# A change to a kernel

A Trainium2 kernel in Tile. Each change is traced through the code before it is run; then its result is given, and at the end why.

## The inputs

From the reference program:

~~~python
D_MODEL = 1024
BATCH = 1
SEQ = 4096
DEPTH = 1
MIX_WIDTH = D_MODEL
GLA_HEADS = 4
GLA_WIDTH = MIX_WIDTH // 2
GLA_DV = GLA_WIDTH // GLA_HEADS
GLA_DK = GLA_DV // 2
GLA_QK = GLA_HEADS * GLA_DK
GLA_GATE_RANK = 16
GLA_GATE_NORM = 16.0
GDN_HEADS = 4
GDN_WIDTH = MIX_WIDTH - GLA_WIDTH
GDN_DK = GDN_WIDTH // GDN_HEADS
GDN_DV = GDN_DK
CONV_WIDTH = 4
CHUNK = 64
LN_EPS = 1e-5
RMS_EPS = 1e-6
ALPHA = (2.0 * DEPTH) ** 0.25
BETA_INIT = (8.0 * DEPTH) ** -0.25
IN_SIZES = (
    GLA_QK,
    GLA_QK,
    GLA_WIDTH,
    GLA_GATE_RANK,
    GLA_WIDTH,
    3 * GDN_WIDTH,
    GDN_HEADS,
    GDN_HEADS,
    GDN_WIDTH,
)
IN_COLS = sum(IN_SIZES)
kernel_name = 'hymba_gla_gdn_deepnorm_adaln'
_first_inputs = setup_inputs
_narrow_inputs = setup_inputs
~~~

The reference program's inputs, by name, type and shape:

~~~text
x: float32 [1, 4096, 1024]
c: float32 [1, 1024]
w_ada: float32 [1, 1024, 3072]
b_ada: float32 [1, 3072]
w_in: float32 [1, 1024, 3608]
gla_w_gate_up: float32 [1, 16, 256]
gla_b_gate: float32 [1, 256]
gla_norm_w: float32 [1, 128]
gdn_conv_w: float32 [1, 4, 1536]
gdn_a_log: float32 [1, 4]
gdn_dt_bias: float32 [1, 4]
gdn_norm_w: float32 [1, 128]
w_out: float32 [1, 1024, 1024]
ln_w: float32 [1, 1024]
ln_b: float32 [1, 1024]
~~~

## The kernel

This version passes the check below. Parts that the changes do not touch are left out, as marked.

~~~python
import math
from contextlib import ExitStack
import numpy as np
import concourse.bass as bass
import concourse.bacc as _bacc
import concourse.tile as _tile
from concourse import mybir
from concourse.masks import make_identity
from concourse._compat import with_exitstack
from concourse.bass_utils import run_bass_kernel_spmd as _run
F32 = mybir.dt.float32
F32R = mybir.dt.float32r
AF = mybir.ActivationFunctionType
ALU = mybir.AluOpType
PSUM = bass.MemoryType.PSUM
DRAM = bass.MemoryType.DRAM
P = 128
D = 1024
KT = D // P
TB = 512
ALPHA = 2.0 ** 0.25
RMS_EPS = 1e-6
LN_EPS = 1e-5
@with_exitstack
def tile_hybrid(ctx, tc, xp, x, c, wada, bada, w_gla, w_vl, w_gdn, w_out, wup, bgate,
                gla_nw, convw, a_log, dt_bias, gdn_nw, ln_w, ln_b, out):
    nc = tc.nc
    T = out.shape[0]
    NB = T // TB
    NCH = T // P
    mul, add, sub = ALU.mult, ALU.add, ALU.subtract
    ysp = nc.dram_tensor("y_spill", (NB, 4, P, 2, TB), F32).ap()
    hsp = nc.dram_tensor("h_spill", (NB, KT, P, 2, TB), F32).ap()
    dsp = nc.dram_tensor("d_spill", (2, NB, 8 * P), F32).ap()
    wsp = nc.dram_tensor("w_spill", (2, 4, P, 2, D), F32).ap()
    lrsp = nc.dram_tensor("lr_spill", (NB, 80, TB), F32).ap()
    usp = nc.dram_tensor("u_spill", (2, NB, 4, 8, 32, 32), F32).ap()
    rsp = nc.dram_tensor("r_spill", (2, NB, 4, 8, 32, 32), F32).ap()
    const = ctx.enter_context(tc.tile_pool(name="const", bufs=1))
    wpool = ctx.enter_context(tc.tile_pool(name="wpool", bufs=8))
    lnp = ctx.enter_context(tc.tile_pool(name="lnp", bufs=2))
    hpool = ctx.enter_context(tc.tile_pool(name="hpool", bufs=9))
    xpool = ctx.enter_context(tc.tile_pool(name="xpool", bufs=3))
    banks = {}
    def share_banks(ph, n):
        banks["proj"] = ph.enter_context(tc.tile_pool(name="pproj", bufs=n, space=PSUM))
        banks["work"] = ph.enter_context(tc.tile_pool(name="pwork", bufs=8 - n, space=PSUM))
    def proj_psum():
        return banks["proj"].tile([P, TB], F32, name="pp", tag="pp")
    def work_psum():
        return banks["work"].tile([P, TB], F32, name="pw", tag="pw")
    def tt(out, a, b, op):
        nc.vector.tensor_tensor(out=out, in0=a, in1=b, op=op)
    def stt(out, a, s, b, op0, op1):
        nc.vector.scalar_tensor_tensor(out=out, in0=a, scalar=s, in1=b, op0=op0, op1=op1)
    last_table = [None]
    def keep_after(ins, other, reason):
        tc.add_manual_dep(ins.ins, other.ins.name,
                          mybir.DependencyInfo(mybir.DependencyClass.NoSync, mybir.DependencyReason.DATA),
                          reason=reason)
    def in_order(ins):
        if last_table[0] is not None:
            keep_after(ins, last_table[0], "table order")
        last_table[0] = ins
    last_mm, side_after = [None], [None]
    def pe(ins):
        if side_after[0] is not None:
            keep_after(ins, side_after[0], "woven order")
        else:
            last_mm[0] = ins
    def mm(out, lhsT, rhs, start, stop):
        pe(nc.tensor.matmul(out, lhsT=lhsT, rhs=rhs, start=start, stop=stop))
    def transpose(out, in_, identity):
        pe(nc.tensor.transpose(out, in_=in_, identity=identity))
    def act(out, in_, func, **kw):
        ins = nc.scalar.activation(out=out, in_=in_, func=func, **kw)
        if func in (AF.Exp, AF.Ln, AF.Silu):
            in_order(ins)
    def load_table():
        in_order(nc.scalar.preload_act_table_set("natural_log_exp_and_others"))
    def load_silu():
        in_order(nc.scalar.preload_act_table_set("silu_and_others"))
    def copy_a(out, in_):
        nc.scalar.copy(out=out, in_=in_)
    ident = const.tile([P, P], F32, name="ident")
    make_identity(nc, ident)
    onecol = const.tile([P, 1], F32, name="onecol")
    nc.gpsimd.memset(onecol, 1.0)
    zerocol = const.tile([P, 1], F32, name="zerocol")
    nc.gpsimd.memset(zerocol, 0.0)
    lnepscol = const.tile([P, 1], F32, name="lnepscol")
    nc.gpsimd.memset(lnepscol, LN_EPS)
    half, minus_half = (const.tile([P, 8], F32, name=n) for n in ("half", "minus_half"))
    nc.gpsimd.memset(half, 0.5)
    nc.gpsimd.memset(minus_half, -0.5)
    grow = const.tile([P, D], F32, name="grow")
    def load_const(ap, shape, name):
        t = const.tile(shape, F32, name=name)
        nc.sync.dma_start(out=t, in_=ap)
        return t
    bada_sb = load_const(bada, [P, 24], "bada_sb")
    modc = const.tile([P, 24], F32, name="modc")
    def mod_col(cb, wt, j, k):
        t = 8 * j + k
        mc = modc[:, t:t + 1]
        nc.vector.scalar_tensor_tensor(out=wt, in0=wt, scalar=1.0, in1=cb, op0=mul, op1=mul, accum_out=mc)
        stt(mc, mc, 0.0 if j == 0 else 1.0, bada_sb[:, t:t + 1], add, add)
    def load_small():
        return (load_const(bgate, [P, 2], "bgate_sb"),
                load_const(gla_nw, [P, 1], "gnw"), load_const(gdn_nw, [P, 1], "dnw"),
                load_const(convw, [P, 12, 4], "convw_sb"),
                load_const(a_log.to_broadcast([P, 4]), [P, 4], "alog_sb"),
                load_const(dt_bias.to_broadcast([P, 4]), [P, 4], "dtb_sb"))
    def prep_w(src, scale=None):
        raw = xpool.tile([P, 1024], F32, name="raw", tag="x")
        nc.sync.dma_start(out=raw, in_=src)
        w = wpool.tile([P, 2, 1024], F32R, name="w", tag="w")
        if scale is None:
            copy_a(w[:, 0], raw)
            tt(w[:, 1], raw, w[:, 0].bitcast(F32), sub)
        else:
            act(w[:, 0], raw, AF.Copy, scale=scale)
            stt(w[:, 1], raw, scale, w[:, 0].bitcast(F32), mul, sub)
        return w
    def raw_out(i):
        raw = xpool.tile([P, 1024], F32, name="wo_raw", tag="x")
        nc.sync.dma_start(out=raw, in_=w_out[i // 4, i % 4])
        return raw
    def keep_out(i, raw):
        raw3 = raw.rearrange("p (k n) -> p k n", k=2)
        tt(raw3, raw3, grow[:, (i // 4) * TB:(i // 4) * TB + TB].unsqueeze(1).to_broadcast([P, 2, TB]), mul)
        hi = xpool.tile([P, 1024], F32R, name="wo_hi", tag="x")
        copy_a(hi, raw)
        lo = xpool.tile([P, 1024], F32R, name="wo_lo", tag="x")
        tt(lo, raw, hi.bitcast(F32), sub)
        nc.sync.dma_start(out=wsp[i // 4, i % 4][:, 0], in_=hi.bitcast(F32))
        nc.sync.dma_start(out=wsp[i // 4, i % 4][:, 1], in_=lo.bitcast(F32))
    def load_out(hf, i):
        w = wpool.tile([P, 2, 1024], F32R, name="w", tag="w")
        nc.sync.dma_start(out=w.bitcast(F32), in_=wsp[hf, i])
        return w
    def pair(pool):
        return pool.tile([P, 2, TB], F32R, name="h", tag="h")
    def halves(pool):
        def room(k):
            t = pair(pool)
            return t[:, 0], t[:, 1]
        return room
    def split(src, room):
        hi, lo = room
        copy_a(hi, src)
        tt(lo, src, hi.bitcast(F32), sub)
        return hi, lo
    def mod_split(xt, k):
        j = k % 2
        nc.vector.tensor_scalar(out=xt[:, j], in0=xt[:, j], scalar1=modc[:, 8 + k:9 + k],
                                scalar2=modc[:, k:k + 1], op0=mul, op1=add)
        t = pair(hpool)
        return split(xt[:, j], (t[:, 0], t[:, 1])), t
    def keep_h(b, tiles):
        for k, t in enumerate(tiles):
            nc.sync.dma_start(out=hsp[b, k], in_=t.bitcast(F32))
    def make_h(b):
        h, tiles = [], []
        for kk in range(4):
            xt = xpool.tile([P, 2, TB], F32, name="xt", tag="x")
            nc.sync.dma_start(out=xt, in_=xp[b, kk])
            for j in range(2):
                parts, t = mod_split(xt, 2 * kk + j)
                h.append(parts)
                tiles.append(t)
        keep_h(b, tiles)
        return h
    def load_h(b):
        h = []
        for k in range(KT):
            t = pair(hpool)
            nc.sync.dma_start(out=t.bitcast(F32), in_=hsp[b, k])
            h.append((t[:, 0], t[:, 1]))
        return h
    def mm3(ps, lhs, rhs, first, last):
        mm(ps, lhsT=lhs[0], rhs=rhs[0], start=first, stop=False)
        mm(ps, lhsT=lhs[0], rhs=rhs[1], start=False, stop=False)
        mm(ps, lhsT=lhs[1], rhs=rhs[0], start=False, stop=last)
    def proj_k(ps, w, h, k):
        cs = slice(k * P, (k + 1) * P)
        mm3(ps, (w[:, 0, cs], w[:, 1, cs]), h[k], k == 0, k == KT - 1)
    def weave(side, main):
        busy = True
        last_mm[0] = None
        while True:
            side_after[0] = last_mm[0] if busy else None
            n = next(side, None)
            side_after[0] = None
            if n is None:
                break
            for _ in range(n):
                busy = busy and next(main, main) is not main
        for _ in main:
            pass
    def power(pool, x, e, name):
        y = pool.tile([P, 8], F32, name=name, tag=name)
        nc.gpsimd.tensor_tensor(out=y, in0=x, in1=e, op=ALU.pow)
        return y
    abt = const.tile([P, NCH, 8], F32, name="abt")
    NC2 = 2 * NCH
    def gtile(name, dt=F32):
        return const.tile([P, 2, NC2], dt, name=name)
    beta, dmid, dneg, ed, edl, een = (gtile(n) for n in ("beta", "dmid", "dneg", "ed", "edl", "een"))
    def gate_scalars():
        tmp4 = xpool.tile([P, 8, P], F32, name="tmp4", tag="x")
        mle = tmp4[:, 0]
        nc.gpsimd.memset(mle, 1.0)
        nc.gpsimd.affine_select(out=mle, in_=mle, compare_op=ALU.is_ge, fill=0.0, base=0,
                                pattern=[[1, P]], channel_multiplier=-1)
        def v4(x):
            return x.rearrange("p q (n h) -> p n q h", h=2)
        def tmp(i):
            return tmp4[:, i, 0:2 * NC2].rearrange("p (q n) -> p q n", q=2)
        a_ = tmp(1)
        dtb4 = dtb_sb.rearrange("p (q h) -> p q h", q=2)
        ab_a = abt[:, :, 0:4].rearrange("p n (q h) -> p n q h", q=2)
        ab_b = abt[:, :, 4:8].rearrange("p n (q h) -> p n q h", q=2)
        tt(v4(a_), ab_a, dtb4.unsqueeze(1).to_broadcast([P, NCH, 2, 2]), add)
        sp = tmp(2)
        load_table()
        act(sp, a_, AF.Abs)
        act(sp, sp, AF.Exp, scale=-1.0)
        act(sp, sp, AF.Ln, bias=onecol)
        stt(sp.rearrange("p q n -> p (q n)"), a_.rearrange("p q n -> p (q n)"), 0.0,
            sp.rearrange("p q n -> p (q n)"), ALU.max, add)
        nega = tmp4[:, 4, 0:4]
        act(nega, alog_sb, AF.Exp)
        nc.vector.tensor_scalar_mul(out=nega, in0=nega, scalar1=-1.0)
        g_ = tmp(3)
        tt(v4(g_), v4(sp), nega.rearrange("p (q h) -> p q h", q=2).unsqueeze(1).to_broadcast([P, NCH, 2, 2]), mul)
        nc.vector.tensor_copy(out=v4(beta), in_=ab_b)
        act(beta, beta, AF.Exp, scale=-1.0)
        nc.vector.tensor_scalar_add(out=beta, in0=beta, scalar1=1.0)
        nc.vector.reciprocal(out=beta, in_=beta)
        gf = g_.rearrange("p q n -> p (q n)")
        pd = work_psum()
        mm(pd[:, 0:2 * NC2], lhsT=mle, rhs=gf, start=True, stop=True)
        act(ed.rearrange("p q n -> p (q n)"), pd[:, 0:2 * NC2], AF.Exp)
        pl = work_psum()
        mm(pl[:, 0:2 * NC2], lhsT=onecol.to_broadcast([P, P]), rhs=gf, start=True, stop=True)
        act(edl.rearrange("p q n -> p (q n)"), pl[:, 0:2 * NC2], AF.Exp)
        mgt = tmp4[:, 6]
        nc.vector.tensor_scalar(out=mgt, in0=mle, scalar1=-1.0, scalar2=1.0, op0=mul, op1=add)
        pn = work_psum()
        mm(pn[:, 0:2 * NC2], lhsT=mgt, rhs=gf, start=True, stop=True)
        act(een.rearrange("p q n -> p (q n)"), pn[:, 0:2 * NC2], AF.Exp)
        nc.vector.tensor_scalar_add(out=mle[0:P // 2], in0=mle[0:P // 2], scalar1=-1.0)
        pm = work_psum()
        mm(pm[:, 0:2 * NC2], lhsT=mle, rhs=gf, start=True, stop=True)
        nc.vector.tensor_copy(out=dmid.rearrange("p q n -> p (q n)"), in_=pm[:, 0:2 * NC2])
        nc.vector.tensor_scalar_mul(out=dneg, in0=dmid, scalar1=-1.0)
        pt = work_psum()
        transpose(pt[:, 0:P], in_=dmid.rearrange("p q n -> p (q n)"), identity=ident)
        rows = tmp4[:, 5]
        copy_a(rows, pt[:, 0:P])
        nc.sync.dma_start(out=dsp.rearrange("t b (n c) -> (t b n) c", c=P), in_=rows)
    with ExitStack() as ph:
        share_banks(ph, 3)
        gp = ph.enter_context(tc.tile_pool(name="gla", bufs=1))
        gp2 = ph.enter_context(tc.tile_pool(name="gla2", bufs=2))
        cb = gp.tile([P, D], F32, name="cb")
        nc.sync.dma_start(out=cb, in_=c.to_broadcast([P, D]))
        m64 = gp.tile([P, 64], F32, name="m64")
        nc.gpsimd.memset(m64, 1.0)
# ... lines 271 to 274 left out
        rmask = gp.tile([P, TB], F32, name="rmask")
        nc.gpsimd.memset(rmask, 1.0)
        nc.gpsimd.memset(rmask.rearrange("p (n c) -> p n c", c=64)[:, :, 0:1], 0.0)
        wvl = gp.tile([P, 2, KT, 280], F32R, name="wvl")
        def prep_wvl(i):
            raw = gp.tile([P, D], F32, name="raw", tag="o")[:, 0:560].rearrange("p (k n) -> p k n", k=2)
            nc.sync.dma_start(out=raw, in_=w_vl[:, 2 * i:2 * i + 2])
            copy_a(wvl[:, 0, 2 * i:2 * i + 2], raw)
            nc.gpsimd.tensor_tensor(out=wvl[:, 1, 2 * i:2 * i + 2], in0=raw,
                                    in1=wvl[:, 0, 2 * i:2 * i + 2].bitcast(F32), op=sub)
        w80 = gp.tile([80, 256], F32R, name="w80")
        lrt = gp.tile([P, 4, 80], F32R, name="lrt")
        nc.gpsimd.memset(lrt.bitcast(F32), 0.0)
        def prep_up():
            raw = xpool.tile([P, D], F32, name="raw", tag="x")[0:80, 0:256]
            nc.gpsimd.memset(raw, 0.0)
            for r in range(3):
                nc.sync.dma_start(out=raw[32 * r:32 * r + 16], in_=wup)
            nc.vector.tensor_copy(out=w80, in_=raw)
            tt(w80[32:64], raw[32:64], w80[32:64].bitcast(F32), sub)
        def v_out(t, b, VS, g, ps):
            copy_a(VS[0:64, g, 0, :], ps[0:64, 0:256])
            copy_a(VS[64:128, g, 1, :], ps[64:128, 0:256])
            if t == 0:
                lr2 = lrt[:, g, 0:64].rearrange("p (r c) -> p r c", r=2)[:, :, 0:16]
                nc.vector.tensor_copy(out=lr2, in_=ps[:, 256:272].unsqueeze(1).to_broadcast([P, 2, 16]))
                tt(lrt[:, g, 64:80], ps[:, 256:272], lrt[:, g, 0:16].bitcast(F32), sub)
                nc.vector.tensor_copy(out=abt[:, 4 * b + g, :], in_=ps[:, 272:280])
        def lr_rows(t, b):
            lr = gp.tile([80, TB], F32R, name="lr", tag="lr")
            if t == 0:
                pt = work_psum()
                for g in range(4):
                    transpose(pt[0:80, g * P:(g + 1) * P], in_=lrt[:, g].bitcast(F32), identity=ident)
                copy_a(lr, pt[0:80])
            else:
                raw = gp.tile([P, TB], F32, name="lr_raw", tag="la")[0:80]
                nc.sync.dma_start(out=raw, in_=lrsp[b])
                copy_a(lr, raw)
            return lr
        def decays(t, lr):
            z = work_psum()
            mm(z, lhsT=w80[:, t * P:(t + 1) * P], rhs=lr, start=True, stop=True)
            la = gp.tile([P, TB], F32, name="la", tag="la")
            act(la, z, AF.Abs, bias=bgate_sb[:, t:t + 1])
            mz = gp.tile([P, TB], F32, name="mz", tag="mz")
            nc.vector.tensor_scalar(out=mz, in0=z, scalar1=bgate_sb[:, t:t + 1], scalar2=0.0,
                                    op0=add, op1=ALU.min)
            load_table()
            act(la, la, AF.Exp, scale=-1.0)
            act(la, la, AF.Ln, bias=onecol)
            tt(mz, mz, la, sub)
            bc = gp.tile([P, TB], F32, name="bc", tag="bc")
            nc.vector.tensor_tensor_scan(out=bc, data0=rmask, data1=mz, initial=0.0, op0=mul, op1=add)
            bc3 = bc.rearrange("p (n c) -> p n c", c=64)
            e2 = gp.tile([P, 8, 64], F32, name="e2", tag="e2")
            tt(e2, bc3, bc3[:, :, 31:32].to_broadcast([P, 8, 64]), sub)
            e1 = gp.tile([P, 8, 64], F32, name="e1", tag="la")
            act(e1, e2, AF.Exp, scale=1.0 / 16)
            e3 = gp.tile([P, 4, 2, 64], F32, name="e3", tag="e3")
            act(e3.rearrange("p g r c -> p (g r c)"), bc, AF.Exp, scale=1.0 / 16)
            act(e2, e2, AF.Exp, scale=-1.0 / 16)
            e4 = gp.tile([P, 8, 64], F32, name="e4", tag="e4")
            tt(e4, bc3[:, :, 63:64].to_broadcast([P, 8, 64]), bc3, sub)
            act(e4, e4, AF.Exp, scale=1.0 / 16)
            return e1, e2, e3, e4
        def from_q(qp, W, e1, e3):
# ... lines 342 to 356 left out
        def scale_k(kp, e2, e4):
            tt(e2, kp.rearrange("p (n c) -> p n c", c=64), e2, mul)
            tt(e4, kp.rearrange("p (n c) -> p n c", c=64), e4, mul)
            return e2, e4
        def from_k(kt_, kh, qt, W):
# ... lines 362 to 368 left out
            khf = kh.rearrange("p n c -> p (n c)")
            pt = work_psum()
            for g in range(4):
                transpose(pt[:, g * P:(g + 1) * P], in_=khf[:, g * P:(g + 1) * P], identity=ident)
            pt4 = pt.rearrange("p (g h c) -> p g h c", g=4, h=2)
            copy_a(W[0:64, :, 0, :, 0:64], pt4[0:64])
            copy_a(W[64:128, :, 1, :, 64:128], pt4[64:128])
            mb = m64.unsqueeze(1).to_broadcast([P, 4, 64])
            for hh in range(2):
                tt(W[0:64, :, 0, hh, 64:128], pas[hh][0:64, 0:4], mb[0:64], mul)
                tt(W[64:128, :, 1, hh, 0:64], pas[hh][64:128, 0:4], mb[64:128], mul)
        def values(t, b, wv, h, VS):
            nw = 256 if t else 280
            vps = [proj_psum() for _ in range(2)]
            for k in range(KT):
                for j in range(2):
                    values_k(vps[j][:, 0:nw], wv, h, k, j)
                yield
            for j in range(2):
                v_out(t, b, VS, j, vps[j])
            for g in range(2, 4):
                ps = proj_psum()
                for k in range(KT):
                    values_k(ps[:, 0:nw], wv, h, k, g)
                    if k % 2:
                        yield
                v_out(t, b, VS, g, ps)
        def values_k(ps, wv, h, k, g):
            ts_ = slice(g * P, (g + 1) * P)
            mm3(ps, (h[k][0][:, ts_], h[k][1][:, ts_]), (wv(0, k), wv(1, k)), k == 0, k == KT - 1)
        def chunks(W, VS, VS_next, o, ss):
            for n in range(8):
                g, r = n // 2, n % 2
                pm = work_psum()
                for hh in range(2):
                    mm(pm[:, hh * P:(hh + 1) * P], lhsT=W[:, g, r, hh, :],
                                     rhs=VS[:, g, r, hh * P:(hh + 1) * P], start=True, stop=True)
                if r == 0:
                    nc.vector.tensor_copy(out=VS[0:64, g, 1, :], in_=pm[0:64, 0:256])
                    copy_a(o[64:128, g, :], pm[64:128, 0:256])
                else:
                    if g < 3:
                        nc.vector.tensor_copy(out=VS[64:128, g + 1, 0, :], in_=pm[64:128, 0:256])
                    elif VS_next is not None:
                        nc.vector.tensor_copy(out=VS_next[64:128, 0, 0, :], in_=pm[64:128, 0:256])
                    copy_a(o[0:64, g, :], pm[0:64, 0:256])
                    sq = gp2.tile([P, 2, P], F32, name="sq", tag="sq")
                    o2 = o[:, g].rearrange("p (h v) -> p h v", h=2)
                    nc.gpsimd.tensor_tensor(out=sq, in0=o2, in1=o2, op=mul)
                    nc.vector.tensor_reduce(out=ss[:, 2 * g:2 * g + 2], in_=sq, op=add, axis=mybir.AxisListType.X)
                yield 2
        def finish(b, t, o, ss, sg):
            o8 = o.rearrange("p g (h v) -> p (g h) v", h=2)
            nc.vector.tensor_scalar(out=ss, in0=ss, scalar1=1.0 / P, scalar2=RMS_EPS, op0=mul, op1=add)
            rs = power(gp2, ss, minus_half, "rs")
            tt(o8, o8, rs.unsqueeze(2).to_broadcast([P, 8, P]), mul)
            yield 10
            for hh in range(2):
                po = work_psum()
                for g in range(4):
                    transpose(po[:, g * P:(g + 1) * P], in_=o8[:, 2 * g + hh], identity=ident)
                yield 1
                po4 = po.rearrange("p (g r c) -> p g r c", g=4, r=2)
                sg4 = sg[:, hh].rearrange("p (g r c) -> p g r c", g=4, r=2)
                for r in range(2):
                    stt(sg4[:, :, r, :], po4[:, :, 1 - r, :], gnw, sg4[:, :, r, :], mul, mul)
            nc.sync.dma_start(out=ysp[b, t], in_=sg)
        def weights():
            v = [prep_w(w_gla[8 + s]) for s in range(2)]
            return (lambda p, k: v[k // 4][:, p, (k % 4) * 256:(k % 4) * 256 + 256], prep_w(w_gla[6], scale=0.125),
                    prep_w(w_gla[7]), [prep_w(w_gla[10 + s]) for s in range(2)])
        small = []
        def first_block():
            h, tiles, wt = [], [], {}
            ps = [proj_psum() for _ in range(3)] + [work_psum() for _ in range(8 - 3)]
            xt = None
            for k in range(KT):
                mt = gp2.tile([P, 2, D], F32, name="mt", tag=("W", "VS")[k % 2])
                nc.sync.dma_start(out=mt, in_=wada[0:16].rearrange("(j k) p d -> k p j d", j=2)[k])
                if k % 2 == 0:
                    xt = xpool.tile([P, 2, TB], F32, name="xt", tag="x")
                    nc.sync.dma_start(out=xt, in_=xp[0, k // 2])
                    prep_wvl(k // 2)
                for j in range(2):
                    mod_col(cb, mt[:, j], j, k)
                if k in (0, 1):
                    wt[2 + k] = prep_w(w_gla[4 + k])
                if k == 2:
                    wt[0] = prep_w(w_gla[0], scale=0.125)
                    small.extend(load_small())
                if k == 3:
                    wt[1] = prep_w(w_gla[1])
                    prep_up()
                parts, t = mod_split(xt, k)
                h.append(parts)
                tiles.append(t)
            keep_h(0, tiles)
            for k in range(KT):
                for g in range(4):
                    values_k(ps[g][:, 0:280], wvl0, h, k, g)
                for i in range(4):
                    proj_k(ps[4 + i], wt[i], h, k)
            return h, wt, ps
        def wvl0(p, k):
            return wvl[:, p, k]
        def last_gates():
            for k in range(KT):
                wt = xpool.tile([P, D], F32, name="wt", tag="x")
                nc.sync.dma_start(out=wt, in_=wada[16 + k])
                mod_col(cb, wt, 2, k)
            for hf in range(2):
                pg = work_psum()
                for k in range(4):
                    kk = 16 + 4 * hf + k
                    mm(pg[:, k * P:(k + 1) * P], lhsT=modc[:, kk:kk + 1].to_broadcast([P, P]),
                                     rhs=ident, start=True, stop=True)
                copy_a(grow[:, hf * TB:(hf + 1) * TB], pg)
        def block(t, b, h, W, VS, sg, first):
            ahead = (t, b) == (1, NB - 1)
            if ahead:
                ws.extend(prep_w(w_gdn[i]) for i in range(2))
            if first is None:
                yield from values(t, b, wv, h, VS)
                if ahead:
                    ws.extend(prep_w(w_gdn[i]) for i in range(2, 4))
            else:
                for g in range(4):
                    v_out(t, b, VS, g, first[g])
            lr = lr_rows(t, b)
            e1, e2, e3, e4 = decays(t, lr)
            load_silu()
            pq, pk = (proj_psum(), proj_psum()) if first is None else first[4:6]
            if first is None:
                for k in range(KT):
                    proj_k(pq, wq, h, k)
                    yield
            qt = from_q(pq, W, e1, e3)
            if first is None:
                for k in range(KT):
                    proj_k(pk, wk, h, k)
                    yield
            kt_, kh = scale_k(pk, e2, e4)
            if t == 0:
                nc.sync.dma_start(out=lrsp[b], in_=lr.bitcast(F32))
            pg = [proj_psum() for _ in range(2)] if first is None else first[6:8]
            if first is None:
                for k in range(KT):
                    for hh in range(2):
# ... lines 517 to 519 left out
                    yield
            else:
                from_k(kt_, kh, qt, W)
            for hh in range(2):
                act(sg[:, hh], pg[hh], AF.Silu)
        def before(st, VS):
            o = gp.tile([P, 4, 256], F32, name="o", tag="o")
            ss = gp2.tile([P, 8], F32, name="ss", tag="ss")
            yield 2
            yield from chunks(st["W"], st["VS"], VS, o, ss)
            yield from finish(st["b"], st["t"], o, ss, st["sg"])
        h, ws0, first = first_block()
        bgate_sb, gnw, dnw, convw_sb, alog_sb, dtb_sb = small
        wv, wq, wk, wg = wvl0, ws0[0], ws0[1], [ws0[2], ws0[3]]
        prev = None
        ws = []
        for it in range(2 * NB + 1):
            t, b = divmod(it, NB)
            new = it < 2 * NB
            if new:
                sg = gp2.tile([P, 2, TB], F32, name="sg", tag="sg")
                W = gp2.tile([P, 4, 2, 2, P], F32, name="W", tag="W")
                VS = gp2.tile([P, 4, 2, 256], F32, name="VS", tag="VS")
                if b == 0:
                    nc.gpsimd.memset(VS[64:128, 0, 0, :], 0.0)
            weave(before(prev, VS if b > 0 and new else None) if prev else iter(()),
                  block(t, b, h, W, VS, sg, first if it == 0 else None) if new else iter(()))
            if new:
                prev = dict(b=b, t=t, W=W, VS=VS, sg=sg)
                if it == 2:
                    last_gates()
                if it == NB:
                    gate_scalars()
                h = make_h(it + 1) if it + 1 < NB else load_h((it + 1) % NB)
                if it == NB - 1:
                    wv, wq, wk, wg = weights()
                elif it == 2 * NB - 1:
                    ws.extend(prep_w(w_gdn[i]) for i in range(4, 8))
    def load_y(b, room):
        y = []
        for kk in range(4):
            yt = xpool.tile([P, 2, TB], F32, name="yt", tag="x")
            nc.sync.dma_start(out=yt, in_=ysp[b, kk])
            y += [split(yt[:, j], room(2 * kk + j)) for j in range(2)]
        return y
    def load_ln(pool, rows):
        got = []
        for ap, tag in rows:
            w = pool.tile([P, D], F32, name=tag + "_ln", tag=tag)
            nc.sync.dma_start(out=w, in_=ap.to_broadcast([P, D]))
            got.append(w)
        return got
    def take(gen, n):
        for _ in range(n):
            if next(gen, gen) is gen:
                return
            yield
    def out_block(b, y, xres, lnw_sb, lnb_sb):
        for g in range(4):
            r0 = b * TB + g * P
            ts_ = slice(g * P, (g + 1) * P)
            xt = xres(g)
            nc.sync.dma_start(out=xt, in_=x[r0:r0 + P])
            st6 = lnp.tile([P, 2, 6], F32, name="st6", tag="st6")
            ps = [proj_psum() for _ in range(2)]
# ... lines 585 to 595 left out
            mv = lnp.tile([P, 2], F32, name="mv", tag="mv")
            nc.vector.bn_aggr(out=mv, in_=st6)
            rl = lnp.tile([P, 1], F32, name="rl", tag="rl")
            act(rl, mv[:, 1:2], AF.Ln, bias=lnepscol)
            act(rl, rl, AF.Exp, scale=-0.5)
            for cs in [slice(0, D)] if r0 + P < T else [slice(0, TB), slice(TB, D)]:
                stt(xt[:, cs], xt[:, cs], mv[:, 0:1], lnw_sb[:, cs], sub, mul)
                stt(xt[:, cs], xt[:, cs], rl, lnb_sb[:, cs], mul, add)
                nc.sync.dma_start(out=out[r0:r0 + P, cs], in_=xt[:, cs])
    with ExitStack() as ph:
        share_banks(ph, 3)
        de = ph.enter_context(tc.tile_pool(name="gdne", bufs=2))
        kqp = ph.enter_context(tc.tile_pool(name="gdnkq", bufs=2))
        dp = ph.enter_context(tc.tile_pool(name="gdn", bufs=1))
        dp2 = ph.enter_context(tc.tile_pool(name="gdn2", bufs=2))
        Rt = dp.tile([P, 8, P], F32, name="Rt")
        nc.gpsimd.memset(Rt, 0.0)
        TP = dp.tile([P, 8, 64], F32, name="TP")
        nc.gpsimd.memset(TP, 0.0)
        T64, Pb = TP[0:64], TP
        halo = dp.tile([P, 6, 3], F32, name="halo")
        def conv(t, b, i, ps):
            u = de.tile([P, TB + 3], F32, name="u", tag="u")
            if b == 0:
                nc.gpsimd.memset(u[:, 0:3], 0.0)
            else:
                nc.gpsimd.tensor_copy(out=u[:, 0:3], in_=halo[:, i])
            copy_a(u[:, 3:], ps)
            nc.gpsimd.tensor_copy(out=halo[:, i], in_=u[:, TB:TB + 3])
            cw = convw_sb[:, (4, 0, 8)[i // 2] + 2 * t + i % 2]
            a = de.tile([P, TB], F32, name="cacc", tag="c2", bufs=3)
            act(a, ps, AF.Copy, scale=cw[:, 3:4])
            for j in (2, 1, 0):
                stt(a, u[:, j:j + TB], cw[:, j:j + 1], a, mul, add)
            return a
        def decay_tiles(t, b, E):
            c0 = 8 * b
            nc.sync.dma_start(out=E.rearrange("p n c -> p (n c)"), in_=dsp[t, b:b + 1].to_broadcast([P, 8 * P]))
            load_table()
            for cc in range(2):
                ns = slice(4 * cc, 4 * cc + 4)
                Ec = E[:, ns, :]
                nc.gpsimd.affine_select(out=Ec, in_=Ec, compare_op=ALU.is_ge, fill=-1e30, base=0,
                                        pattern=[[0, 4], [1, P]], channel_multiplier=-1)
                for n in range(4 * cc, 4 * cc + 4):
                    act(E[:, n], E[:, n], AF.Exp, bias=dneg[:, t, c0 + n:c0 + n + 1])
        def sumsq(KQ, which, name):
            acc = dp2.tile([P, 8], F32, name=name, tag=name, bufs=4)
            banks = []
            for cc in range(2):
                pk = work_psum()
                for j in range(4):
                    transpose(pk[:, j * P:(j + 1) * P], in_=KQ[j % 2][:, 2 * cc + j // 2, which, :],
                                        identity=ident)
                for j in range(4):
                    jk = dp.tile([P, P], F32, name="jk", tag="jk")
                    act(jk, pk[:, j * P:(j + 1) * P], AF.Square, accum_out=acc[:, 4 * cc + j:4 * cc + j + 1])
                banks.append(pk)
            nc.vector.tensor_scalar_add(out=acc, in0=acc, scalar1=RMS_EPS)
            return acc, banks
        def key_side(st):
            t, c0, KQ = st["t"], 8 * st["b"], st["KQ"]
            ssk, kps = sumsq(KQ, 0, "ssk")
            f_ = dp2.tile([P, 8], F32, name="f_", tag="f_")
            nc.vector.reciprocal(out=f_, in_=ssk)
            tt(f_, f_, beta[:, t, c0:c0 + 8], mul)
            fe = dp2.tile([P, 8], F32, name="fe", tag="fe")
            tt(fe, f_, een[:, t, c0:c0 + 8], mul)
            kdec = dp2.tile([P, 8, P], F32, name="kdec", tag="kdec")
            for cc in range(2):
                tt(kdec[:, 4 * cc:4 * cc + 4, :], kps[cc].rearrange("p (n c) -> p n c", c=P),
                   fe[:, 4 * cc:4 * cc + 4].unsqueeze(2).to_broadcast([P, 4, P]), mul)
            yield 2
            s = power(dp2, ssk, half, "s")
            st.update(f_=f_, kdec=kdec, s=s)
        def gram(st):
            t, b, KQ, E, f_ = (st[n] for n in ("t", "b", "KQ", "E", "f_"))
            AQ = dp2.tile([P, 8, 2, P], F32, name="AQ", tag="AQ")
# ... lines 674 to 686 left out
            U = dp.tile([P, 32, 32], F32, name="U", tag="EU")
            for rg in range(4):
                nc.sync.dma_start(out=U[32 * rg:32 * rg + 32], in_=usp[t, b].rearrange("bl n c i -> (bl n) c i"))
            R = dp.tile([P, 8, 32], F32, name="R", tag="R")
# ... lines 691 to 695 left out
            for c_ in range(31):
                mc, w_ = c_ // 4 + 1, 31 - c_
                tp = dp.tile([P, 8, 32], F32, name="tp", tag="tp")
# ... lines 699 to 703 left out
            Rd = dp.tile([P, 8, 32], F32, name="Rd", tag="Rd")
            for bl in range(4):
                nc.sync.dma_start(out=Rd[32 * bl:32 * bl + 32],
                                  in_=rsp[t, b].rearrange("rg m (bl n) i -> bl m rg (n i)", bl=4)[bl])
            eq, _ = sumsq(KQ, 1, "ssq")
            nc.vector.tensor_scalar_mul(out=eq, in0=eq, scalar1=RMS_EPS * P)
            st.update(AQ=AQ, Rd=Rd, eq=eq)
            yield 4
        def inverse_head(st):
            Rd = st["Rd"]
            Td = dp.tile([P, 8, 32], F32, name="Td", tag="Td")
            nc.vector.transpose(out=Td.rearrange("p n i -> p (n i)"), in_=Rd.rearrange("p n i -> p (n i)"))
            for bl in range(4):
                bs = slice(32 * bl, 32 * bl + 32)
                nc.gpsimd.tensor_copy(out=Rt[bs, :, bs], in_=Rd[bs])
            for bl in range(2):
                bs = slice(32 * bl, 32 * bl + 32)
                copy_a(T64[bs, :, bs], Td[bs])
            st["Td"] = Td
        def inverse(st):
            AQ, Rd, Td = st["AQ"], st["Rd"], st["Td"]
            Pa = dp.tile([P, 8, 32], F32, name="Pa", tag="Pa")
            def bank():
                return work_psum().rearrange("p (n c) -> p n c", n=8)[:, :, 0:32]
            q = [slice(32 * i, 32 * i + 32) for i in range(4)]
            pp = [bank() for _ in range(2)]
            for j in range(8):
                for i in range(2):
                    top, bot = q[2 * i], q[2 * i + 1]
                    mm(pp[i][bot, j], lhsT=AQ[top, j, 0, bot], rhs=Td[top, j], start=True, stop=True)
            for i in range(2):
                copy_a(Pa[q[2 * i + 1]], pp[i][q[2 * i + 1]])
            yield 2
            pr, pt = [bank() for _ in range(2)], bank()
            for j in range(8):
                for i in range(2):
                    top, bot = q[2 * i], q[2 * i + 1]
                    mm(pr[i][top, j], lhsT=Pa[bot, j], rhs=Rd[bot, j], start=True, stop=True)
                mm(pt[q[1], j], lhsT=Rd[q[1], j], rhs=Pa[q[1], j], start=True, stop=True)
            act(T64[q[1], :, q[0]], pt[q[1]], AF.Copy, scale=-1.0)
            for i in range(2):
                act(Rt[q[2 * i], :, q[2 * i + 1]], pr[i][q[2 * i]], AF.Copy, scale=-1.0)
            yield 2
            pp = work_psum().rearrange("p (n c) -> p n c", n=8)
            for j in range(8):
                mm(pp[64:128, j], lhsT=AQ[0:64, j, 0, 64:128], rhs=T64[:, j], start=True, stop=True)
            copy_a(Pb[64:128], pp[64:128])
            yield 2
            pr = work_psum().rearrange("p (n c) -> p n c", n=8)
            for j in range(8):
                mm(pr[0:64, j], lhsT=Pb[64:128, j], rhs=Rt[64:128, j, 64:128], start=True, stop=True)
            act(Rt[0:64, :, 64:128], pr[0:64], AF.Copy, scale=-1.0)
        def new_values(st):
            vT, s = st["vT"], st["s"]
            vp = st["vp"] = dp.tile([P, 8, P], F32, name="vp", tag="vp")
            for cc in range(2):
                pv = work_psum()
                for j in range(4):
                    ch = 2 * cc + j // 2
                    transpose(pv[:, j * P:(j + 1) * P], in_=vT[j % 2][:, ch * P:(ch + 1) * P], identity=ident)
                tt(vp[:, 4 * cc:4 * cc + 4, :], pv.rearrange("p (n c) -> p n c", c=P),
                   s[:, 4 * cc:4 * cc + 4].unsqueeze(2).to_broadcast([P, 4, P]), mul)
                yield 1
        def scan(st, ch):
            AQ, kdec, KQ, t, vp, ss = (st[n] for n in ("AQ", "kdec", "KQ", "t", "vp", "ss"))
            S = state[0]
# ... lines 770 to 775 left out
            zr = dp.tile([P, 2, P], F32, name="zr", tag="zr")
# ... lines 777 to 782 left out
            z = dp.tile([P, 2, P], F32, name="z", tag="z")
# ... lines 784 to 793 left out
            Sn = dp2.tile([P, 2, P], F32, name="S", tag="S")
# ... lines 795 to 801 left out
            for j in js:
                jk = dp.tile([P, P], F32, name="jk", tag="jk")
# ... lines 804 to 819 left out
        def zero_state():
            S = dp2.tile([P, 2, P], F32, name="S", tag="S")
            nc.gpsimd.memset(S, 0.0)
            return S
        def qk_products(st, h):
            for i in range(4):
                ps = proj_psum()
                for k in range(KT):
                    proj_k(ps, ws[i], h, k)
                    if (st["t"], st["b"], k) == (1, 0, 4):
                        ws[4 + i] = prep_w(w_gdn[12 + i])
                    yield
                a = conv(st["t"], st["b"], i, ps)
                act(st["KQ"][i % 2][:, :, i // 2, :], a.rearrange("p (n c) -> p n c", c=P), AF.Silu)
                st["there"] = i + 1
        def vg_products(st, h):
            for i in range(4, 6):
                ps = proj_psum()
                for k in range(KT):
                    proj_k(ps, ws[i], h, k)
                    if (st["t"], st["b"]) == (0, NB - 1) and k in (0, 4):
                        ws[2 * i - 8 + k // 4] = prep_w(w_gdn[2 * i + k // 4])
                    yield
                act(st["vT"][i % 2], conv(st["t"], st["b"], i, ps), AF.Silu)
            ps = [proj_psum() for _ in range(2)]
            for k in range(KT):
                for hh in range(2):
                    proj_k(ps[hh], ws[6 + hh], h, k)
                yield
            for hh in range(2):
                act(st["sg"][:, hh], ps[hh], AF.Silu)
        def first_half(new, last, done):
            if done is not None:
                yield from norm_gate(done)
            if last is not None:
                yield from new_values(last)
            if new is not None:
                while new.get("there", 0) < 2:
                    yield 1
                decay_tiles(new["t"], new["b"], new["E"])
                if last is not None:
                    inverse_head(last)
                yield 8
                yield from key_side(new)
            elif last is not None:
                inverse_head(last)
                yield 3
            if last is not None:
                yield 4 if done is not None else 10
                yield from inverse(last)
        def second_half(new, last):
            if last is not None:
                last["ss"] = dp2.tile([P, 8], F32, name="ss", tag="ss")
            if new is not None:
                yield 5
                yield from gram(new)
            if last is not None:
                for ch in range(4):
                    yield from scan(last, ch)
        state = [None]
        sts = {}
        for it in range(2 * NB + 2):
            t, b = divmod(it, NB)
            new, last, done = None, sts.get(it - 1), sts.pop(it - 2, None)
            if it < 2 * NB:
                new = sts[it] = dict(t=t, b=b)
                new["KQ"] = [kqp.tile([P, 4, 2, P], F32, name="KQ", tag=f"KQ{j}") for j in range(2)]
                new["E"] = dp.tile([P, 8, P], F32, name="E", tag="EU")
            if last is not None and last["b"] == 0:
                state[0] = dp2.tile([P, 2, P], F32, name="S", tag="S")
                nc.gpsimd.memset(state[0], 0.0)
            if it == 2 * NB:
                lnw_sb, = load_ln(dp2, [(ln_w, "kdec")])
                lnb_sb, = load_ln(dp, [(ln_b, "EU")])
                load_table()
                xr = dp2.tile([P, 2, D], F32, name="xr", tag="AQ")
                xr = [xr[:, 0], xr[:, 1]]
                def xres0(g):
                    if g in (1, 2):
                        return xr[g - 1]
                    return (dp2 if g else xpool).tile([P, D], F32, name="xr", tag="sg" if g else "x")
                late = out_block(0, y0, xres0, lnw_sb, lnb_sb)
            if it == 2 * NB + 1:
                def y1_room(k):
                    if k < 4:
                        got = kqp.tile([P, 2, TB], F32R, name="y1", tag=f"KQ{k % 2}")
                    elif k == 4:
                        got = dp2.tile([P, 4, TB], F32R, name="y1", tag="AQ")
# ... lines 908 to 911 left out
                    elif k == 6:
                        got = dp2.tile([P, 2, TB], F32R, name="y1", tag="kdec")
                    else:
                        return [dp.tile([P, TB], F32R, name="y1", tag=f"vT{j}") for j in range(2)]
# ... lines 916 to 925 left out
            if new:
                new["vT"] = [dp.tile([P, TB], F32, name="vT", tag=f"vT{j}") for j in range(2)]
                new["sg"] = dp2.tile([P, 2, TB], F32, name="sg", tag="sg")
# ... lines 929 to 934 left out
        xr = dp2.tile([P, 2, D], F32, name="xr", tag="AQ")
        xr = [xr[:, 0], xr[:, 1]]
        for n, _ in enumerate(out_block(1, y1, xres0, lnw_sb, lnb_sb)):
            if n == 16:
                y = load_y(2, halves(hpool))
    with ExitStack() as ph:
        share_banks(ph, 3)
        ypool = ph.enter_context(tc.tile_pool(name="ypool", bufs=8))
        fp = ph.enter_context(tc.tile_pool(name="fin", bufs=1))
        fp2 = ph.enter_context(tc.tile_pool(name="fin2", bufs=3))
        lnw_sb, lnb_sb = load_ln(fp, [(ln_w, "lnw"), (ln_b, "lnb")])
        def xres(g):
            return fp2.tile([P, D], F32, name="xres", tag="xres")
# ... lines 948 to 951 left out
def _layout(inputs):
    f = {k: np.asarray(v) for k, v in inputs.items()}
    x = f["x"][0]
    T = x.shape[0]
    NB = T // TB
    xp = np.ascontiguousarray(x.reshape(NB, TB, 4, 2, P).transpose(0, 2, 4, 3, 1))
# ... lines 958 to 962 left out
    def cols(name, i):
        a = sizes[name][0] + i * P
        return w_in[:, a:a + P].reshape(KT, P, P).transpose(1, 0, 2).reshape(P, 1024)
# ... lines 966 to 987 left out
def kernel(**inputs):
    arrays = _layout(inputs)
    T = arrays[1][1].shape[0]
    nc = _bacc.Bacc("TRN2", target_bir_lowering=False, num_devices=1)
    aps = [nc.dram_tensor(n, a.shape, mybir.dt.from_np(a.dtype), kind="ExternalInput").ap() for n, a in arrays]
    out = nc.dram_tensor("out_0_dram", (T, D), F32, kind="ExternalOutput").ap()
    with _tile.TileContext(nc) as tc:
        tile_hybrid(tc, *aps, out)
    nc.finalize() if not nc.is_finalized() else None
    r = _run(nc, [{n: a for n, a in arrays}], core_ids=[0])
    return np.asarray(r.results[0]["out_0_dram"]).reshape(1, T, D)
~~~

## The check

Each version is built for the chip and then run in the instruction-level simulator with its race detector on. The run must end, and the outputs must be finite and agree with the reference within bounds. A version can fail by a data race, a semaphore race, a deadlock, NaN or inf, wrong values, a read of memory that it has not written, or a refusal by the build. The simulator fills memory that was never written with NaN and refuses most reads of bytes that still belong to an earlier tile. Tile gives a tile its slot at its first write; tiles of one tag take their slots in the order in which the code first writes them, while other ready work may be reordered; a deadlock over slots is found when the kernel is built.

## Change 1, to the kernel above

~~~diff
--- before.py
+++ after.py
@@ -153,18 +153,20 @@
         return hi, lo
     def mod_split(xt, k):
         j = k % 2
-        nc.vector.tensor_scalar(out=xt[:, j], in0=xt[:, j], scalar1=modc[:, 8 + k:9 + k],
-                                scalar2=modc[:, k:k + 1], op0=mul, op1=add)
+        act(xt[:, j], xt[:, j], AF.Identity, scale=modc[:, 8 + k:9 + k], bias=modc[:, k:k + 1])
         t = pair(hpool)
         return split(xt[:, j], (t[:, 0], t[:, 1])), t
     def keep_h(b, tiles):
         for k, t in enumerate(tiles):
             nc.sync.dma_start(out=hsp[b, k], in_=t.bitcast(F32))
-    def make_h(b):
+    def load_x(b, kk):
+        xt = xpool.tile([P, 2, TB], F32, name="xt", tag="x")
+        nc.sync.dma_start(out=xt, in_=xp[b, kk])
+        return xt
+    def make_h(b, ahead=()):
         h, tiles = [], []
         for kk in range(4):
-            xt = xpool.tile([P, 2, TB], F32, name="xt", tag="x")
-            nc.sync.dma_start(out=xt, in_=xp[b, kk])
+            xt = ahead[kk] if kk < len(ahead) else load_x(b, kk)
             for j in range(2):
                 parts, t = mod_split(xt, 2 * kk + j)
                 h.append(parts)
@@ -261,7 +263,7 @@
         copy_a(rows, pt[:, 0:P])
         nc.sync.dma_start(out=dsp.rearrange("t b (n c) -> (t b n) c", c=P), in_=rows)
     with ExitStack() as ph:
-        share_banks(ph, 3)
+        share_banks(ph, 4)
         gp = ph.enter_context(tc.tile_pool(name="gla", bufs=1))
         gp2 = ph.enter_context(tc.tile_pool(name="gla2", bufs=2))
         cb = gp.tile([P, D], F32, name="cb")
@@ -308,9 +310,7 @@
                     transpose(pt[0:80, g * P:(g + 1) * P], in_=lrt[:, g].bitcast(F32), identity=ident)
                 copy_a(lr, pt[0:80])
             else:
-                raw = gp.tile([P, TB], F32, name="lr_raw", tag="la")[0:80]
-                nc.sync.dma_start(out=raw, in_=lrsp[b])
-                copy_a(lr, raw)
+                nc.sync.dma_start(out=lr.bitcast(F32), in_=lrsp[b])
             return lr
         def decays(t, lr):
             z = work_psum()
@@ -396,7 +396,7 @@
         def values_k(ps, wv, h, k, g):
             ts_ = slice(g * P, (g + 1) * P)
             mm3(ps, (h[k][0][:, ts_], h[k][1][:, ts_]), (wv(0, k), wv(1, k)), k == 0, k == KT - 1)
-        def chunks(W, VS, VS_next, o, ss):
+        def chunks(W, VS, VS_next, o, ss, steps):
             for n in range(8):
                 g, r = n // 2, n % 2
                 pm = work_psum()
@@ -416,7 +416,7 @@
                     o2 = o[:, g].rearrange("p (h v) -> p h v", h=2)
                     nc.gpsimd.tensor_tensor(out=sq, in0=o2, in1=o2, op=mul)
                     nc.vector.tensor_reduce(out=ss[:, 2 * g:2 * g + 2], in_=sq, op=add, axis=mybir.AxisListType.X)
-                yield 2
+                yield steps
         def finish(b, t, o, ss, sg):
             o8 = o.rearrange("p g (h v) -> p (g h) v", h=2)
             nc.vector.tensor_scalar(out=ss, in0=ss, scalar1=1.0 / P, scalar2=RMS_EPS, op0=mul, op1=add)
@@ -437,10 +437,10 @@
             v = [prep_w(w_gla[8 + s]) for s in range(2)]
             return (lambda p, k: v[k // 4][:, p, (k % 4) * 256:(k % 4) * 256 + 256], prep_w(w_gla[6], scale=0.125),
                     prep_w(w_gla[7]), [prep_w(w_gla[10 + s]) for s in range(2)])
-        small = []
+        small, x_next = [], []
         def first_block():
             h, tiles, wt = [], [], {}
-            ps = [proj_psum() for _ in range(3)] + [work_psum() for _ in range(8 - 3)]
+            ps = [proj_psum() for _ in range(4)] + [work_psum() for _ in range(4)]
             xt = None
             for k in range(KT):
                 mt = gp2.tile([P, 2, D], F32, name="mt", tag=("W", "VS")[k % 2])
@@ -462,6 +462,7 @@
                 parts, t = mod_split(xt, k)
                 h.append(parts)
                 tiles.append(t)
+            x_next.extend(load_x(1, kk) for kk in range(2))
             keep_h(0, tiles)
             for k in range(KT):
                 for g in range(4):
@@ -526,7 +527,7 @@
             o = gp.tile([P, 4, 256], F32, name="o", tag="o")
             ss = gp2.tile([P, 8], F32, name="ss", tag="ss")
             yield 2
-            yield from chunks(st["W"], st["VS"], VS, o, ss)
+            yield from chunks(st["W"], st["VS"], VS, o, ss, 2 if st["t"] else 3)
             yield from finish(st["b"], st["t"], o, ss, st["sg"])
         h, ws0, first = first_block()
         bgate_sb, gnw, dnw, convw_sb, alog_sb, dtb_sb = small
@@ -550,7 +551,7 @@
                     last_gates()
                 if it == NB:
                     gate_scalars()
-                h = make_h(it + 1) if it + 1 < NB else load_h((it + 1) % NB)
+                h = make_h(it + 1, x_next if it == 0 else ()) if it + 1 < NB else load_h((it + 1) % NB)
                 if it == NB - 1:
                     wv, wq, wk, wg = weights()
                 elif it == 2 * NB - 1:
@@ -631,14 +632,16 @@
         def decay_tiles(t, b, E):
             c0 = 8 * b
             nc.sync.dma_start(out=E.rearrange("p n c -> p (n c)"), in_=dsp[t, b:b + 1].to_broadcast([P, 8 * P]))
-            load_table()
             for cc in range(2):
                 ns = slice(4 * cc, 4 * cc + 4)
                 Ec = E[:, ns, :]
                 nc.gpsimd.affine_select(out=Ec, in_=Ec, compare_op=ALU.is_ge, fill=-1e30, base=0,
                                         pattern=[[0, 4], [1, P]], channel_multiplier=-1)
-                for n in range(4 * cc, 4 * cc + 4):
-                    act(E[:, n], E[:, n], AF.Exp, bias=dneg[:, t, c0 + n:c0 + n + 1])
+        def decay_exps(t, b, E):
+            c0 = 8 * b
+            load_table()
+            for n in range(8):
+                act(E[:, n], E[:, n], AF.Exp, bias=dneg[:, t, c0 + n:c0 + n + 1])
         def sumsq(KQ, which, name):
             acc = dp2.tile([P, 8], F32, name=name, tag=name, bufs=4)
             banks = []
@@ -733,7 +736,7 @@
                     mm(pp[i][bot, j], lhsT=AQ[top, j, 0, bot], rhs=Td[top, j], start=True, stop=True)
             for i in range(2):
                 copy_a(Pa[q[2 * i + 1]], pp[i][q[2 * i + 1]])
-            yield 2
+            yield 3
             pr, pt = [bank() for _ in range(2)], bank()
             for j in range(8):
                 for i in range(2):
@@ -867,6 +870,8 @@
             if last is not None:
                 yield 4 if done is not None else 10
                 yield from inverse(last)
+            if new is not None:
+                decay_exps(new["t"], new["b"], new["E"])
         def second_half(new, last):
             if last is not None:
                 last["ss"] = dp2.tile([P, 8], F32, name="ss", tag="ss")
~~~

### Trace

1. The hunks, in the diff's order.
 - `mod_split`: the VectorE `tensor_scalar` becomes a ScalarE `act(..., AF.Identity, scale=modc[...], bias=modc[...])`, in place on `xt[:, j]`.
 - `load_x` is factored out and `make_h` gains `ahead`; pool tag "x" (3 slots).
 - `share_banks(ph, 4)` in the first phase: "pp" goes from 3 to 4 PSUM banks, "pw" from 5 to 4.
 - `lr_rows`, t == 1: the DMA writes `lr.bitcast(F32)` directly; the staging tile on tag "la" goes.
 - `chunks` gains `steps`; `before` passes 3 for t = 0 and 2 for t = 1.
 - `first_block`: `ps` is 4 proj tiles plus 4 work tiles; `x_next` receives two early loads of block 1.
 - Main loop: `make_h(it + 1, x_next if it == 0 else ())`.
 - `decay_tiles` loses `load_table` and the Exps, which move to `decay_exps`, called at the end of `first_half`.
 - `inverse`: one `yield 2` becomes `yield 3`.

2. `mod_split`. Is the operand form legal and the value the same? ScalarE computes `func(scale * in + bias)`, and the Trainium skill's ScalarE page allows scale and bias as per-partition [128,1] pointers. The removed line computed `xt * modc[8+k] + modc[k]`, with the same columns in the same roles. `mod_col` writes both columns earlier in the same k trip: j = 0 writes column k and j = 1 writes 8+k. Identity is not in the tuple `(AF.Exp, AF.Ln, AF.Silu)`, so it joins no order chain. The skill lists identity among the cheap functions in every table set. This closes.

3. Early x loads. Tag "x" has three slots. In `first_block` the last xt is first written at k = 6 and last read by `mod_split` at k = 7. After it come x_next[0] and x_next[1], written by DMA. Does anything else take "x" before `make_h(1, x_next)`? At it = 0 the block runs `v_out`, `lr_rows`, `decays`, `from_q`, `scale_k` and `from_k`, and its printed lines take no "x" tile. `last_gates` comes only at it == 2. Then `make_h` reads ahead[0] and ahead[1] and loads kk = 2 and 3, each waiting for an older xt whose readers are already written. `xp[1, 0]` and `xp[1, 1]` are the right rows. This closes.

4. `first_block` with the new banks. The eight tiles are ps[0..3] from "pp" and ps[4..7] from "pw". The first k trip writes `values_k(ps[g][:, 0:280], ...)` for g = 0..3 and `proj_k(ps[4 + i], ...)` for i = 0..3. Each tile is [P, 512] F32, 2 KiB, one bank. After k = 0, "pp" is full at 4 of 4 and "pw" is full at 4 of 4. No "pw" slot is spare.

5. Who frees a "pw" slot next? At it = 0, `prev` is None, so the side generator is `iter(())` and only `block(0, 0, ..., first)` is traced. Its order is:
 - `v_out(t, b, VS, g, first[g])` for g = 0..3. This reads ps[0..3], all "pp". It frees four "pp" slots and no "pw" slot.
 - `lr = lr_rows(t, b)`. With t == 0 this does `pt = work_psum()` and transposes into it. That is the fifth "pw" tile, and its first write needs a slot held by ps[4], ps[5], ps[6] or ps[7].
 - `decays(t, lr)`: `z = work_psum()`, the sixth.

 Under the old split, `ps` was 3 proj plus 5 work tiles, so ps[3] was a "pw" tile and `v_out` at g = 3 freed it for pt. Under the new split that release falls in the other pool.

6. Can any of ps[4..7] be released before pt is written?
 - ps[4] is pq. Its reader is `from_q(pq, W, e1, e3)`, whose body is partly left out. It takes e1 and e3, and the slot cannot go back before its readers, which the printed order puts after `decays`.
 - ps[5] is pk. `scale_k` does `tt(e2, kp..., e2, mul)` and `tt(e4, kp..., e4, mul)`. Both need e2 and e4, which are Exps of bc. bc needs mz, which reads z; z is the matmul on `rhs=lr`; lr is `copy_a(lr, pt[0:80])`. So pk waits for pt.
 - ps[6] and ps[7] are pg. The reader is `act(sg[:, hh], pg[hh], AF.Silu)`. Its data needs only the finished matmuls, so reordering could in principle run it early.

7. Could the Silus run before pt and free ps[6] and ps[7]? `act` passes Silu to `in_order`, which calls `keep_after(ins, last_table[0], "table order")`, a NoSync dependency on the previous table instruction. Going back along the chain: first Silu, `load_silu()`, Exp of e4, Exp of e2, Exp of e3, Exp of e1, Ln of la, Exp of la, `load_table()`. Any further links added inside the hidden part of `from_q` would only lengthen it. The Exp of la reads `act(la, z, AF.Abs, ...)`, so it needs z, then lr, then pt. The Silus are therefore behind pt as well.

8. As for pq, could `from_q` release it without e1? The hidden lines would have to read pq in full without using e1 and e3, whose only visible role is to scale q. The order edge does not settle that by itself, but the visible arguments and the matching `scale_k` form point to a data dependence on e1. On that reading all four holders of "pw" wait on pt, and pt waits on one of them. The Trainium skill does not say how Tile reports this; the statement of the check does: a deadlock over slots is found when the kernel is built.

9. The remaining places, briefly. In the t == 1 branch of `lr_rows`, lrsp holds `lr.bitcast(F32)` stored at t = 0, values already rounded to F32R by `copy_a`. Reloading the same bytes gives the same lr, and shape [80, 512] matches. This closes.

10. `chunks` with steps 3 and `inverse` with `yield 3` only alter how many main steps are woven between. `weave` as printed stops advancing main when `next(main, main) is main`, so running out of main work is harmless.

11. `decay_exps`. E is written by DMA and `affine_select` in `decay_tiles`. The next reader of E visible is `gram`, which unpacks `st["E"]` in `second_half`. `key_side` unpacks t, b and KQ and uses beta and een, not E. So the Exps still precede the first use in trace order. dneg comes from `gate_scalars`, and the new bias index is the old one. Where the load of the Silu table sits in this phase is not shown, and nothing printed hinges on it.

12. Weighing. Steps 2, 3, 9, 10 and 11 close. The fault is the 4/4 bank split: `first_block` fills all four "pw" banks, `v_out` returns only "pp" banks, and the `work_psum()` of `lr_rows` cannot get a slot, since pk (through e2 and e4) and pg (through the table order) depend on its result, and pq takes e1 and e3. It is met in the very first block, on every schedule. The forecast is a slot deadlock found at build time.

Verdict before the run: it deadlocks (chance of passing: 4 in 100).

### Result

The version deadlocked.

~~~text
DeadlockException: Deadlock detected!
Tile pw_501 (needed by I-502, InstMatmult from kernel.py::74) is waiting for a slot of tag 'pw' (without tag= or offset=, a tile's tag is its name) of pool 'pwork' (bufs=4); all of that tag's slots are held by pw_125, pw_126, pw_127, pw_128.
Tile pp_803 (needed by I-805, InstMatmult from kernel.py::72) is waiting for a slot of tag 'pp' (without tag= or offset=, a tile's tag is its name) of pool 'pproj' (bufs=4); all of that tag's slots are held by pp_622, pp_623, pp_700, pp_738.
Tile xt_1016 (needed by I-1017, InstDMACopy from kernel.py::164) is waiting for a slot of tag 'x' of pool 'xpool' (bufs=3); all of that tag's slots are held by xt_1006, xt_986, xt_996.
Tile h_993 (needed by I-994, InstTensorCopy from kernel.py::84) is waiting for a slot of tag 'h' (without tag= or offset=, a tile's tag is its name) of pool 'hpool' (bufs=9); all of that tag's slots are held by h_574, h_578, h_582, h_586, h_592, h_596, h_602, h_606, h_989.
If the tiles on a line above must be live at the same time, raise bufs= for their tag or give some of them another tag.
  line 999, in kernel: with _tile.TileContext(nc) as tc:
~~~

## Trying a fix

Steps 4 to 7 found it: pw_125 to pw_128, filling bufs=4 of pwork, are ps[4] to ps[7], and pw_501 is pt of `lr_rows`; the other three lines queue behind. The repair must let `v_out`, which precedes pt, release "pw" slots; swapping the pools keeps 4/4.

~~~diff
--- before.py
+++ after.py
@@ -441,5 +441,5 @@
         def first_block():
             h, tiles, wt = [], [], {}
-            ps = [proj_psum() for _ in range(4)] + [work_psum() for _ in range(4)]
+            ps = [work_psum() for _ in range(4)] + [proj_psum() for _ in range(4)]
             xt = None
             for k in range(KT):
~~~

With the pools swapped, `v_out` empties all four "pw" slots before pt and z, and pq, pk and pg hold exactly four "pp" slots until read, before block 1 asks for any. The remaining risk is four "pw" slots in later blocks: the two pas tiles, likely all that `from_k` hides, its pt and a po alive across `yield 1` make four. That just fits. ScalarE's modulation and the moved Exps keep their dependencies. Chance of passing: 88 in 100.

The patched version passed the check.

The run confirms the cause and shows that the patch cures it; it was not run on a chip. The swap adds no dependency by hand, only changes which readers the next tile of each tag waits for, and takes back nothing of the change: the 4/4 split, early loads and moved Exps stay. The forecast's count of four live "pw" tiles guesses at left-out lines of `from_k`; the pass shows only that the slots suffice. No hunk was tested alone. The word "must" in the try is too strong: taking pt and z from the "pp" tag, whose slots `v_out` frees, would also break this wait; that was not run.

## Why change 1 failed

A tile's slot returns only after its readers, so a first write deadlocks when all of its tag's slots are held and each holder has a reader that depends on that write. The check states that such a deadlock is found at build. Before the change, the first of the five "pw" tiles, ps[3], was read by `v_out`, which needs nothing from `lr_rows`; that one early release protected `pt`.

On a chip. The build stops while the instructions are being ordered, so no program exists and nothing reaches a chip.

The trace in hindsight. The forecast was right, and steps 4, 5 and 7 decided it. Step 8 is an inference, since the body of `from_q` is left out; the run settles its doubt, as no holder was released. Step 6 is wrong that this body is "partly left out": lines 342 to 356 are the whole body, so nothing printed shows how pq is read. Step 3 relied on the printed lines of a partly hidden `block`; the "x" wait in the message was downstream, for the patched version keeps those early loads and passes. Step 11 rests on left-out lines too, since no printed line calls `first_half` or `second_half`, and its remark that nothing printed hinges on the Silu table's load is too strong: `decay_exps` moves a `load_table()` in the same order chain as the Silus of `qk_products` and `vg_products`. Only the pass of the patched version bears that step out.

To carry over. When a change re-divides slots, such as PSUM banks, between two tags, list which tag each live tile holds and check that at each next first write its tag has a free slot or a holder none of whose uses depends on that write.
